# A change to a kernel

A Trainium2 kernel in raw Bass. Each change is traced through the code before it is run; then its result is given, and at the end why.

## The inputs

From the reference program:

~~~python
D_MODEL = 1024
BATCH = 1
SEQ = 256
DEPTH = 2
CONV_WIDTH = D_MODEL
CONV_K = 3
POOL_WIDTH = D_MODEL
POOL_GROUPS = 4
POOL_WINDOWS = (2, 4, 8, 16)
N_HEADS = 16
N_KV_HEADS = 4
HEAD_DIM = D_MODEL // N_HEADS
WINDOW = 128
BLOCK = 128
N_BUCKETS = 32
MAX_DISTANCE = 128
N_BRANCHES = 3
D_FF = -(-8 * D_MODEL // (3 * 256)) * 256
EPS = 1e-6
NEG_INF = -1e30
Q_WIDTH = N_HEADS * HEAD_DIM
KV_WIDTH = N_KV_HEADS * HEAD_DIM
IN_SIZES = (CONV_WIDTH, CONV_WIDTH, CONV_WIDTH, POOL_WIDTH, Q_WIDTH, KV_WIDTH, KV_WIDTH,
            D_MODEL, D_MODEL, D_MODEL)
IN_TOTAL = sum(IN_SIZES)
DEPTH_2 = 1
HG_HEADS = 4
HG_HD = 128
HG_WIDTH = HG_HEADS * HG_HD
HG_CHUNK = 64
NSA_HEADS = 8
NSA_KV_HEADS = 2
NSA_HD = 64
NSA_GROUP = NSA_HEADS // NSA_KV_HEADS
NSA_WIDTH = NSA_HEADS * NSA_HD
NSA_KV_WIDTH = NSA_KV_HEADS * NSA_HD
N_BRANCH = 3
CMP_BLOCK = 32
CMP_STRIDE = 16
CMP_HIDDEN = 256
SLC_BLOCK = 64
SLC_TOPK = 16
SLC_Q_CHUNK = 64
WIN = 512
WIN_Q_BLOCK = 128
ROPE_DIM = NSA_HD // 4
def setup_inputs(seed=0):
    out = dict(first_inputs(seed))
    for name, value in second_inputs(seed + 1).items():
        if name != "x":
            out[name + "_2"] = value
    return out
def setup_inputs(seed=0):
    import zlib
    import numpy as np
    out = dict(_drawn_inputs(seed))
    spreads = {}
    factors = {'pool_scale': 4.122,
     'attn_sink': 27.697,
     'g_ffn': 2.9,
     'g_final': 2.683,
     'norm1_g_2': 6.708,
     'hg_norm_g_2': 21.408,
     'q_norm_g_2': 91.269,
     'k_norm_g_2': 29.9,
     'pe_cmp_2': 200.0,
     'norm2_g_2': 19.899,
     'conv_b_2': 20.029}
    for name, (base, spread) in spreads.items():
        noise = np.random.default_rng([zlib.crc32(name.encode()), seed]).standard_normal(out[name].shape)
        drawn = base * np.exp(spread * noise) if base else spread * noise
        out[name] = __import__('jax').numpy.asarray(drawn.astype(out[name].dtype))
    for name, factor in factors.items():
        out[name] = (out[name] * factor).astype(out[name].dtype)
    return out
~~~

## The kernel

This version passes the check below. Parts that the changes do not touch are left out, as marked.

~~~python
from contextlib import ExitStack
import math
import numpy as np
import concourse.bass as bass
from concourse import mybir
F32 = mybir.dt.float32
F32R = mybir.dt.float32r
I32 = mybir.dt.int32
ALU = mybir.AluOpType
ACT = mybir.ActivationFunctionType
AX = mybir.AxisListType
P = 128
T = 256
NT = T // P
D = 1024
KT = D // P
L = 2
H1, KV1, HD = 16, 4, 64
PAIRS1 = H1 // 2
# ... lines 20 to 25 left out
FJ = FF // T
HELD = 2
EPS = 1e-6
# ... lines 29 to 35 stand in the diff
PI_LOW = 3.1415925
HG = 4
H2 = 8
NCMP = (T - 32) // 16 + 1
# ... lines 40 to 42 left out
PW = T + 2 * PADW
# ... lines 44 to 61 left out
assert all(len(steps) == ATT_STEPS for steps in ATT_LAYER)
# ... lines 63 to 65 left out
assert len(ADA_AT) == ADA_L
# ... lines 67 to 119 left out
    at, out = 0, {}
# ... lines 121 to 124 left out
PARAMS, NPARAM = columns(
    [("layer", L * 48), ("b_ada", 48), ("norm1", 8), ("norm2", 8),
     ("lb", 2 * HG), ("g_cols", 4), ("pe", 32), ("w_cmp2k", 256), ("w_cmp2v", 128),
     ("conv_w2", 132), ("conv_b2", 44), ("w_ng", KT * 24)])
# ... lines 129 to 132 left out
def kernel_body(nc, x_in, stream, ada, params, consts, masks, positions, rel_bias,
                      onehot, inv_count, sink, bias_rows, rows_in, c_in, norm_rows, out):
    with ExitStack() as ctx:
        def sb(name, shape, dt=F32):
            return ctx.enter_context(nc.sbuf_tensor(name, shape, dt))
        def sem(name):
            return ctx.enter_context(nc.semaphore(name))
# ... lines 140 to 154 left out
        prm = sb("prm", [P, NPARAM])
# ... lines 156 to 162 left out
        rel_bias_sb = sb("rel_bias_sb", [33, H1])
# ... lines 164 to 199 left out
        S1 = one(2, 2, T)
# ... lines 201 to 203 left out
        pads = one(3, 2 * PW)
# ... lines 205 to 215 left out
        def q_heads(j, odd):
            a = 4 * j % (H1 // 2) + odd
            return (q_first if j < 2 else q_last), slice(HD * odd, HD * (odd + 1)), \
                slice(HD * (1 - odd), HD * (2 - odd)), slice(a, a + 3, 2)
        onehot_sb = ao_first.rearrange("p a b -> p (a b)")[0:33, 0:512]
# ... lines 221 to 263 left out
        ang, turns, sinT, cosT = (two(NT, 8) for _ in range(4))
        q_ss, q_std, q_rec = (two(NT, NQ) for _ in range(3))
        k_ss, k_std, k_rec = (two(NT, NK) for _ in range(3))
        ho_ss, ho_dev, ho_rec = (two(NT, HG) for _ in range(3))
# ... lines 268 to 272 left out
        junk = arena[:, 0:KT * T].rearrange("p (a t) -> p a t", a=4)
        gate_sum, up_sum = S1[:, 1], stage
        conv_sum = arena[:, 8 * HG * T + 6 * T:8 * HG * T + 10 * T].rearrange("p (a b c) -> p a b c", a=2, b=2)
        moved = arena[:, D:D + 2 * T].rearrange("p (a t) -> p a t", a=2)
        junk2 = arena[:, 6 * KT * T:7 * KT * T].rearrange("p (a t) -> p a t", a=4)
        moved_tile = arena[:, 6144:6144 + NT * D].rearrange("p (n k t) -> p n k t", n=NT, k=KT)
# ... lines 279 to 288 left out
        bank = [psum[:, i, :] for i in range(8)]
        mod_dram = nc.dram_tensor("mod_rows", (2, D), F32, kind="Internal").ap()
        bias_dram = nc.dram_tensor("bias_by_distance", (H1 * SHIFTS * (SKEW + 1),), F32, kind="Internal").ap()
# ... lines 292 to 305 left out
        def prmc(name, a=0, n=None):
            at, w = PARAMS[name]
            return prm[:, at + a:at + (w if n is None else a + n)]
        def cc(name, a=0, n=None):
            at, w = CONSTS[name]
            return cst[:, at + a:at + (w if n is None else a + n)]
# ... lines 312 to 320 stand in the diff
                prmc("layer", 48 * l + 24, 24)
        w_loaded = [sem(f"w_loaded{i}") for i in range(RING)]
        small_loaded = sem("small_loaded")
        tables_in = sem("tables_in")
        bias_loaded = sem("bias_loaded")
        x_loaded = [sem("x_loaded0"), sem("x_loaded1")]
# ... lines 327 to 332 stand in the diff
        bias_out = sem("bias_out")
        bias_in = [sem(f"bias_in{g}") for g in range(H1 // BIAS_HEADS)]
# ... lines 335 to 339 left out
        x_ready = sem("x_ready")
# ... lines 341 to 345 left out
        h_ready = sem("h_ready")
# ... lines 347 to 497 left out
        def _(sp):
            w_, n_ = first_widths()
            sp.dma_start(x[:, 0, :], x_in[0:P, :]).then_inc(x_loaded[0], 16)
            sp.dma_start(ring[:, 0, 0:CHUNK // 2], stream[0][:, 0:CHUNK // 2]).then_inc(first_loaded, 16)
            sp.dma_start(x[:, 1, :], x_in[P:T, :]).then_inc(x_loaded[1], 16)
# ... lines 503 to 510 stand in the diff
            for dst, src in ((sinks[:, :], sink.partition_broadcast(P)),
                             (invc[:, :], inv_count.partition_broadcast(P))):
                sp.dma_start(dst, src).then_inc(small_loaded, 16)
            looped = AT[L, "c1v", 1] // RING * RING
            with sp.Fori(1, looped // RING) as it:
                for s in range(RING):
                    src = stream[it * RING + s]
                    sp.wait_ge(wl_ready, it * (2 * RING) + 2 * (s + 1 - RING))
                    sp.dma_start(ring[:, s, :], src).then_inc(w_loaded[s], 16)
            for g in range(looped, NCHUNKS):
                sp.wait_ge(wl_ready, 2 * (g - RING + 1))
                if STREAM[g - RING] in UNSPLIT:
                    sp.wait_ge(cmp_used, UNSPLIT.index(STREAM[g - RING]) // 2 + 1)
                sp.dma_start(ring[:, g % RING, :], stream[g]).then_inc(w_loaded[g % RING], 16)
            for i, q in enumerate(QUARTERS["rows"]):
                sp.wait_ge(out_ready, i + 1)
                sp.dma_start(out[q[0] * P:(q[0] + 1) * P, q[1] * 2 * T:(q[1] + 1) * 2 * T], x_quarter(q)) \
                    .then_inc(out_done, 16)
# ... lines 529 to 534 stand in the diff
                           by_distance.unsqueeze(1).broadcast_to([H1, SHIFTS, SKEW])).then_inc(bias_out, 16)
            pool.wait_ge(bias_out, 16)
            def bias_group(g):
# ... lines 538 to 553 left out
            for dst, src in ((rows_sb[:, :], rows_in.partition_broadcast(P)), (pair_mask[:, :], masks)):
                pool.dma_start(dst, src).then_inc(block2_loaded, 16)
# ... lines 556 to 568 left out
            pool.wait_ge(x_ready, 8 * L + 4)
# ... lines 570 to 580 left out
            for i in range(2):
                pool.wait_ge(*((x_scaled, NT) if i == 0 else (x_ready, 24)))
                pool.dma_start(gain[:, :], mod_dram[i].partition_broadcast(P)).then_inc(row_loaded, 16)
        @block.tensor
        def _(pe):
            def chunk(x, w, part):
                return split_of(x)[:, part, :].rearrange("p (k n) -> p k n", n=w)
# ... lines 588 to 591 left out
            def turn_tile(n, i, banks):
                for kt in range(KT):
                    if kt % 4 == 0:
                        pe.wait_ge(xs_ready, 4 * n + 2 * i + kt // 4 + 1)
                    mm = pe.transpose(bank[banks[kt // 4]][:, kt % 4 * P:(kt % 4 + 1) * P], xs[:, i, kt * P:(kt + 1) * P], ident)
                    if kt % 4 == 3:
                        mm.then_inc(tile_turned, 1)
# ... lines 599 to 606 stand in the diff
                    mm.then_inc(x_turned, 1)
            def product(out_, a, b, first, last):
                pe.matmul(out_, a[0], b[0], start=first, stop=False)
                pe.matmul(out_, a[0], b[1], start=False, stop=False)
                return pe.matmul(out_, a[1], b[0], start=False, stop=last)
            def project(b, c, rhs, ready={}, at=0, kts=KT, parts=(0, 1)):
                w = [chunk(c, T, part) for part in range(2)]
                to, cols = ([a(m) for m in range(2)] for a in (lambda m: bank[b][:, m * T:(m + 1) * T],
                                                               lambda m: slice(m * P, (m + 1) * P)))
                for m in parts:
                    for k in range(kts):
                        if m == parts[0] and k % 4 == 0:
                            high_wait(c, 1 if kts < KT else k // 4)
                        if m == parts[0] and k in ready:
                            pe.wait_ge(*ready[k])
                        for part in range(2):
                            pe.matmul(to[m], w[0][:, at + k, cols[m]], rhs[:, part, at + k, :],
                                      start=m == parts[0] and k + part == 0, stop=False)
                for m in parts:
                    for k in range(kts):
                        if m == parts[0] and k % 4 == 0:
                            split_wait(c, 1 if kts < KT else k // 4)
                        mm = pe.matmul(to[m], w[1][:, at + k, cols[m]], rhs[:, 0, at + k, :],
                                       start=False, stop=m == parts[-1] and k == kts - 1)
                return mm
            def project_both(b, c, parts=(0, 1), ready={}):
                w = [chunk(c, T, part) for part in range(2)]
                for m in parts:
                    for k in range(KT):
                        if m == 0 and k % 4 == 0:
                            high_wait(c, k // 4)
                        if m == 0 and k in ready:
                            pe.wait_ge(*ready[k])
                        pe.matmul(bank[b + m].rearrange("p (a t) -> p a t", a=2), w[0][:, k, m * P:(m + 1) * P], h[:, :, k, :],
                                  start=k == 0, stop=False)
                for m in parts:
                    for k in range(KT):
                        if m == 0 and k % 4 == 0:
                            split_wait(c, k // 4)
                        mm = pe.matmul(bank[b + m][:, T:2 * T], w[1][:, k, m * P:(m + 1) * P], h[:, 0, k, :],
                                       start=False, stop=k == KT - 1)
                return mm
            def tile_highs(b, c, i, half):
# ... lines 650 to 652 left out
                for m in range(2):
                    to = bank[b + m].rearrange("p (a t) -> p a t", a=2)[:, :, i * P:(i + 1) * P]
                    for k in range(4 * half, 4 * half + 4):
                        pe.matmul(to, w[:, k, m * P:(m + 1) * P], h[:, :, k, i * P:(i + 1) * P],
                                  start=i + k == 0, stop=False)
            def tile_lows(b, c, at, last):
                w = chunk(c, T, 1)
                for m in range(2):
                    for k in range(KT):
                        if m == 0 and k % 4 == 0:
                            split_wait(c, k // 4)
                        mm = pe.matmul(bank[b + m][:, T + at.start:T + at.stop], w[:, k, m * P:(m + 1) * P], h[:, 0, k, at],
                                       start=False, stop=last and k == KT - 1)
                return mm
            def project_rows(c, lhs, half, banks, ready={}, parts=(0, 1), ks=range(4)):
                k0 = 4 * half
                w = [chunk(c, 2 * T, part) for part in range(2)]
                for i in parts:
                    at = slice(i * P, (i + 1) * P)
                    for k in ks:
                        if i == parts[0] and k % 2 == 0:
                            high_wait(c, k // 2)
                        if i == parts[0] and k0 + k in ready:
                            pe.wait_ge(*ready[k0 + k])
                        for part in range(2):
                            pe.matmul(bank[banks[i]], lhs[:, part, k0 + k, at], w[0][:, k, :],
                                      start=k0 + k + part == 0, stop=False)
                for i in parts:
                    at = slice(i * P, (i + 1) * P)
                    for k in ks:
                        if i == parts[0] and k % 2 == 0:
                            split_wait(c, k // 2)
                        mm = pe.matmul(bank[banks[i]], lhs[:, 0, k0 + k, at], w[1][:, k, :],
                                       start=False, stop=k0 + k == KT - 1)
# ... lines 687 to 693 stand in the diff
                    for k in kts if 0 in weights else ():
                        if m == parts[0] and k % 4 == 0:
                            high_wait(c, k // 4)
# ... lines 697 to 707 stand in the diff
            def down(c, j, parts=(0, 1), ks=range(2), halves_=range(2), weights=(0, 1)):
                w = [chunk(c, D, part) for part in range(2)]
                def each(which, last):
                    for i in parts:
                        at = slice(i * P, (i + 1) * P)
                        for k in ks:
# ... lines 714 to 716 left out
                            for n in halves_:
                                cols = slice(n * 2 * T, (n + 1) * 2 * T)
                                for part in range(1 if which else 2):
                                    mm = pe.matmul(bank[4 + 2 * i + n], feed[:, part, place, at], w[which][:, k, cols],
                                                   start=j + k + part + which == 0, stop=last and j == FJ - 1 and k == 1)
                    return mm
                for which in weights:
                    mm = each(which, which == 1)
                return mm
            def two_token_jobs(names, bs, t, turned):
                (l, first), (_, second) = names
                rows_in_ = tile_rows(t)
                project_tokens(bs[0], (l, *first), (0,), ready=rows_in_)
                project_tokens(bs[1], (l, *second), (0,), range(4))
                turn_tile(t + 1, 1, turned)
                project_tokens(bs[1], (l, *second), (0,), range(4, KT))
                project_tokens(bs[0], (l, *first), (1,), ready=rows_in_).then_inc(job_done, 1)
                project_tokens(bs[1], (l, *second), (1,)).then_inc(job_done, 1)
# ... lines 735 to 739 left out
            for l in range(L):
                def scores(i):
# ... lines 742 to 746 left out
                    for hh in range(2):
                        head = 2 * p + hh
                        q_ = (q_first if head < H1 // 2 else q_last)[:, head % (H1 // 2), n * P:(n + 1) * P]
                        for part in range(2):
                            mm = pe.matmul(bank[4 + hh][:, 0:T], q_, k_pair[:, part, p // 2, :],
                                           start=part == 0, stop=part == 1)
                    mm.then_inc(s_done, 1)
                def turn(i):
# ... lines 755 to 759 left out
                    for hh in range(2):
                        for s in range(2):
                            mm = pe.transpose(bank[6][:, (2 * hh + s) * P:(2 * hh + s + 1) * P],
                                              S1[:, i % 2, hh, s * P:(s + 1) * P], ident)
                    mm.then_inc(pt_done, 1)
                def values(p):
# ... lines 766 to 768 left out
                    for hh in range(2):
                        for s in range(2):
                            mm = pe.matmul(bank[7][hh * HD:(hh + 1) * HD, 0:T],
                                           v1[:, s, p // 2 * HD:(p // 2 + 1) * HD], PT[:, hh, s, :],
# ... lines 773 to 781 stand in the diff
                    if name == "wo" and j % 2 == 0:
                        pe.wait_ge(*release(("wt", j + 1), l))
                    elif name in ("gate", "up"):
# ... lines 785 to 789 left out
                    if name == "kd":
                        if j == 0:
                            pe.wait_ge(act_evac, l * len(ACT_JOBS) + act_count(("k", 0)))
# ... lines 793 to 803 stand in the diff
                        if j == 0:
                            pe.wait_ge(yin_ready, l * 4 + 4)
                        mm = project(b, c, feed)
                    elif name == "wp":
                        pe.wait_ge(pm_ready, l * 4 + j + 1)
                        mm = project(b, c, feed, at=2 * j, kts=2)
# ... lines 810 to 873 left out
            def level(i):
# ... lines 875 to 881 left out
                for hd in range(HG):
                    for m in range(1 if last else 2):
                        tile = slice(m * P, (m + 1) * P)
                        if i == 0:
                            to, k_, q_ = bank[6 + hd // 2][:, (hd % 2 * 2 + m) * P:(hd % 2 * 2 + m + 1) * P], hk, hq[:, hd, tile]
                        else:
                            late = slice(hd * P, (hd + 1) * P) if last else slice((2 * hd + m) * P // 2, (2 * hd + m + 1) * P // 2)
                            to, k_, q_ = bank[6 + i % 2][:, late], hkh, hq_late[:, i % 2, late]
                        mm = pe.matmul(to, k_[:, hd, tile], q_, start=True, stop=True)
                mm.then_inc(level_done, 1)
            def rows(name, j, lhs, half, banks, ready={}, parts=(0, 1), ks=range(4)):
# ... lines 893 to 984 left out
            def scores2(q):
# ... lines 986 to 989 left out
                n, _, ps = unit2(2 * q)
# ... lines 991 to 1010 left out
            def values2(q):
                n, _, ps = unit2(2 * q)
# ... lines 1013 to 1170 left out
            for a in range(2):
                down(last, FJ - 1, (0,), halves_=(a,), weights=(0,))
            for a in range(2):
                down(last, FJ - 1, (0,), halves_=(a,), weights=(1,)).then_inc(down_used, 1)
            for a in range(2):
                down(last, FJ - 1, (1,), halves_=(a,)).then_inc(down_used, 1)
        @block.scalar
# ... lines 1178 to 1184 stand in the diff
                    if x in BEFORE:
                        act.wait_ge(*chunk_read(BEFORE[x]))
                if x == (0, "v", 0):
# ... lines 1188 to 1194 left out
            def square(k, order, i):
                q = QUARTERS[order][i]
                act.wait_ge(x_ready, 4 * k + i + 1)
                act.activation(junk[:, i], x_quarter(q), ACT.Square, accum_out=sum_sq[:, q[0], q[1]:q[1] + 1]) \
                    .then_inc(sq_ready, 1)
            def deviation(k, i):
                act.wait_ge(var_ready, 2 * k + i + 1)
                act.activation(dev[:, i:i + 1], var[:, i:i + 1], ACT.Sqrt, bias=eps_col, scale=1.0 / D).then_inc(std_ready, 1)
            def load_sqrt():
                act.activation(warm[:, 0:1], eps_col, ACT.Sqrt)
# ... lines 1205 to 1213 stand in the diff
                                             ACT.Copy, scale=g[:, kt:kt + 1])
                    ins.then_inc(t_high, 1)
            def tile_high_(t, i, banks):
# ... lines 1217 to 1220 left out
            def tile_moved(t, i, a, banks, g, shift):
                act.wait_ge(tile_turned, 4 * t + 2 * i + a + 1)
                for kt in range(4 * a, 4 * a + 4):
                    ins = act.activation(moved_tile[:, i, kt, :], bank[banks[a]][:, kt % 4 * P:(kt % 4 + 1) * P], ACT.Identity,
                                         bias=shift[:, kt:kt + 1], scale=g[:, kt:kt + 1])
                ins.then_inc(kt_moved, 1)
            act.wait_ge(x_ready, 4)
            def halves(b):
                return bank[b].rearrange("p (a b) -> p a b", a=2)
            for l in range(L):
                g_mix, g_ffn, _, _ = layer_params(l)
                if l == 0:
                    load_sqrt()
                    first_square(0)
# ... lines 1235 to 1246 stand in the diff
                    for hh in range(2):
                        act.activation(S1[:, i % 2, hh, :], S1[:, i % 2, hh, :], ACT.Exp, scale=-1.0,
                                       bias=nm[:, i % 2, hh:hh + 1], accum_out=rs[:, i % 2, hh:hh + 1])
# ... lines 1250 to 1260 left out
                for k, (name, j) in enumerate(LAYER_JOBS):
                    if name == "gate" and 2 <= j <= FJ - HELD:
                        next_high((l, "down", j - 2))
                    src = halves(k % 4)
# ... lines 1265 to 1271 left out
                    elif name in ("gate", "up") and j >= 1:
# ... lines 1273 to 1275 left out
                        if name == "gate":
                            next_high((l, name, j))
                            act.wait_ge(*release((name, j), l))
                            src = gate_sum
                    if (name, j) in GATES:
# ... lines 1281 to 1283 left out
                        act.activation(sig[:, i % 4], src, ACT.Tanh, scale=0.5) \
                            .then_inc(sig_ready if name == "gate" else act_evac, 1)
                    elif name == "q":
                        for odd in range(2):
                            q_, own, _, heads = q_heads(j, odd)
                            e = act.copy(q_[own, heads, :], src[own])
                        e.then_inc(q_high, 1)
                    elif name == "k":
                        for i in range(NT):
                            e = act.copy(k_twice[:, i], src[:, i, :].rearrange("p (h d) -> p h d", h=KV1).unsqueeze(2)
                                         .broadcast_to([P, KV1, 2, HD]))
                        e.then_inc(act_evac, 1)
                    elif name == "kd":
                        act.copy(k_pair[:, 0, 2 * j:2 * j + 2, :], src).then_inc(kd_high, 1)
                    elif name == "v":
# ... lines 1299 to 1305 stand in the diff
                            act.wait_ge(dve_evac, l * len(DVE_JOBS) + dve_count(("x", j - 1)))
                        act.copy(stage, src).then_inc(act_evac, 1)
                    elif name == "u":
                        if j >= 1:
                            act.wait_ge(pm_ready, l * 4 + j)
                        act.copy(padded[:, :, PADW:PADW + T], src).then_inc(act_evac, 1)
# ... lines 1312 to 1316 left out
                    if name == "wo" and j == 2:
                        square(2 * l + 1, "columns", 2)
                        deviation(2 * l + 1, 0)
# ... lines 1320 to 1322 left out
                        deviation(2 * l + 1, 1)
# ... lines 1324 to 1347 left out
                if l + 1 < L:
                    square(2 * l + 2, "rows", 0)
                    square(2 * l + 2, "rows", 1)
                    deviation(2 * l + 2, 0)
# ... lines 1352 to 1355 left out
                    deviation(2 * l + 2, 1)
# ... lines 1357 to 1398 left out
            def forget(j, b):
                job_wait("hf", j)
                pairs = slice(2 * j, 2 * j + 2)
                act.activation(hsig[:, pairs, :], halves(b), ACT.Sigmoid)
                act.activation(hk[:, pairs, :], halves(b), ACT.Sigmoid, scale=-1.0).then_inc(act_evac, 1)
            def queries(j, b):
                job_wait("hq", j)
                pairs = slice(2 * j, 2 * j + 2)
# ... lines 1407 to 1414 left out
            def hidden_gate(kv):
# ... lines 1416 to 1418 left out
                act.activation(hidg[:, kv], hidg[:, kv], ACT.Copy, scale=0.5, bias=0.5).then_inc(hid_sig, 1)
# ... lines 1420 to 1464 left out
            def keys_out():
                act.wait_ge(qk_turned, 2)
                for i in range(NT):
                    src, at = bank[2 + i].rearrange("p (a t) -> p a t", a=4), slice(i * P, (i + 1) * P)
# ... lines 1469 to 1622 left out
            deviation(5, 0)
# ... lines 1624 to 1627 left out
            deviation(5, 1)
# ... lines 1629 to 1657 left out
        def _(dve):
# ... lines 1659 to 1677 left out
            def split_value(dst, at, value):
                link(dve.tensor_copy(dst[:, 0, at], value))
                return low(dst[:, 1, at], value, dst[:, 0, at])
            dve.memset(eps_col, EPS).then_inc(x_ready, 1)
            dve.memset(padded, 0.0).then_inc(x_ready, 1)
            dve.memset(small[:, 57:58], 0.0).then_inc(x_ready, 1)
            dve.memset(small[:, 58:59], 0.0).then_inc(x_ready, 1)
            dve.wait_ge(x_ready, 4)
# ... lines 1686 to 1691 left out
            def first_square(i):
                dve.wait_ge(x_loaded[i], 16)
                link(dve.scalar_tensor_tensor(junk[:, 2 * i + 1], x[:, i, 2 * T:D], 1.0, x[:, i, 2 * T:D], ALU.mult, ALU.mult,
                                              accum_out=sum_sq[:, i, 1:2]))
            def first_variance(i):
                dve.wait_ge(sq_ready, 2 * i + 2)
# ... lines 1698 to 1708 stand in the diff
                        h[:, 0, kt, at].bitcast(F32), op1=ALU.subtract).then_inc(h_ready, 1)
            def scaled_tile(k, i):
                inverse(k, i)
                dve.wait_ge(gain_in, 16 * k)
                for a in range(2):
                    part = slice(a * 2 * T, (a + 1) * 2 * T)
                    stt(xs[:, i, part], x[:, i, part], inv_dev[:, i:i + 1], gain[:, part], op1=ALU.mult).then_inc(xs_ready, 1)
# ... lines 1716 to 1722 left out
            def add_quarter(q, b, scale=1.0):
                stt(x_quarter(q), bank[b], scale, x_quarter(q)).then_inc(x_ready, 1)
            for l in range(L):
                g_mix, g_ffn, p_scale, conv_w = layer_params(l)
                sink_sb = sinks[:, l * H1:(l + 1) * H1]
                if l == 0:
# ... lines 1729 to 1741 stand in the diff
                    u = i % 2
                    dve.wait_ge(s_done, l * UNITS1 + i + 1)
                    if i >= 2:
# ... lines 1745 to 1752 left out
                    for hh in range(2):
                        ins = dve.tensor_tensor_reduce(
                            S1[:, u, hh, :], bank[4 + hh][:, 0:T], bias_t[:, 2 * p + hh, k0:k0 + T], -HD ** -0.5,
                            minus_sinks[:, l * H1 + 2 * p + hh:l * H1 + 2 * p + hh + 1], ALU.add, ALU.min, nm[:, u, hh:hh + 1])
# ... lines 1757 to 1759 left out
                def softmax_out(i):
# ... lines 1761 to 1764 left out
                    for hh in range(2):
                        ins = dve.tensor_scalar(S1[:, u, hh, :], S1[:, u, hh, :], rd[:, u, hh:hh + 1], None, ALU.mult)
                    ins.then_inc(p_ready, 1)
                for k, (name, j) in enumerate(LAYER_JOBS):
# ... lines 1769 to 1772 left out
                    src = halves(k % 4)
# ... lines 1774 to 1782 left out
                    if name == "q":
                        dve.wait_ge(q_high, l * 4 + j + 1)
                        for odd in range(2):
                            q_, own, other, heads = q_heads(j, odd)
                            ins = low(q_[other, heads, :], src[own], q_[own, heads, :])
                        ins.then_inc(dve_evac, 1)
                    elif name == "kd":
                        dve.wait_ge(kd_high, l * 2 + j + 1)
                        low(k_pair[:, 1, pair, :], src, k_pair[:, 0, pair, :]).then_inc(dve_evac, 1)
                    if (name, j) == ("x", 0):
                        link(dve.memset(upad, 0.0))
                    if name == "x":
                        dve.wait_ge(act_evac, l * len(ACT_JOBS) + act_count(("c", j)))
                        dve.tensor_tensor(upad[:, :, 1:1 + T], src, stage, ALU.mult).then_inc(dve_evac, 1)
# ... lines 1797 to 1807 left out
                    elif name == "b":
                        if j >= 1:
                            dve.wait_ge(yin_ready, l * 4 + j)
                        dve.tensor_tensor(tmp, src, y1, ALU.mult).then_inc(dve_evac, 1)
# ... lines 1812 to 1835 left out
                    elif name == "wa":
                        i = GATES.index(("ga", j))
                        dve.wait_ge(act_evac, l * len(ACT_JOBS) + act_count(("ga", j)))
                        gated(merged[:, pair, :], sig[:, i % 4], src).then_inc(dve_evac, 1)
                    elif name == "wp":
                        i = GATES.index(("gp", j))
                        dve.wait_ge(act_evac, l * len(ACT_JOBS) + act_count(("gp", j)))
                        gated(tmp, sig[:, i % 4], src).then_inc(dve_evac, 1)
# ... lines 1844 to 1853 left out
                    elif name == "wt":
                        i = GATES.index(("gt", j))
                        dve.wait_ge(act_evac, l * len(ACT_JOBS) + act_count(("gt", j)))
                        gated(tmp, sig[:, i % 4], src).then_inc(dve_evac, 1)
# ... lines 1858 to 1881 left out
                    elif (name, j) == ("gate", 0):
                        dve.wait_ge(sig_ready, l * FJ + j + 1)
                        i = GATES.index((name, j))
                        gated(tmp, sig[:, i % 4], src).then_inc(dve_evac, 1)
# ... lines 1886 to 1889 left out
                    elif name == "up":
                        dve.wait_ge(dve_evac, l * len(DVE_JOBS) + dve_count(("gate", j)))
                        if j == 0:
                            stt(tmp, tmp, 0.5, src, op1=ALU.mult).then_inc(tok_ready, 1)
                            dve.wait_ge(tok_turned, l + 1)
                            split_value(feed, slice(0, 2), src).then_inc(act_ready, 1)
# ... lines 1896 to 1960 left out
            def final_in(i, a):
# ... lines 1962 to 1964 left out
                dve.wait_ge(x_ready, 16 + 2 * i + a + 1)
                dve.tensor_tensor(xs[:, i, a * 2 * T:(a + 1) * 2 * T], x_quarter(q), gain[:, a * 2 * T:(a + 1) * 2 * T],
                                  ALU.mult).then_inc(xg_ready, 1)
            def final_out(i):
# ... lines 1969 to 1982 left out
                for a in range(2):
                    part = slice(a * 2 * T, (a + 1) * 2 * T)
                    dve.tensor_scalar(xs[:, i, part], xs[:, i, part], inv2[:, one_], None, ALU.mult).then_inc(xs_ready, 1)
            def final_x(i):
                for a in range(2):
                    part = slice(a * 2 * T, (a + 1) * 2 * T)
                    ins = stt(x[:, i, part], x[:, i, part], inv_dev[:, i:i + 1], gain[:, part], op1=ALU.mult)
                ins.then_inc(x_scaled, 1)
            def final_moved(i, a):
                dve.wait_ge(tile_turned, 4 * (2 * L - 1) + 2 * i + a + 1)
                for k in range(4):
                    kt = 4 * a + k
# ... lines 1995 to 1997 left out
            def tile_split(n, i, a):
                if n == 1 or i == a:
                    dve.wait_ge(kt_moved, 2 * n + (i if n == 0 else 2 * i + a) + 1)
                kts, at = slice(4 * a, 4 * a + 4), slice(i * P, (i + 1) * P)
                value = moved_tile[:, i, kts, :]
                link(dve.tensor_copy(h[:, 0, kts, at], value))
                low(h[:, 1, kts, at], value, h[:, 0, kts, at]).then_inc(kt_ready, 1)
# ... lines 2005 to 2072 left out
            def level_blocks(i):
                pairs = blocks_of(hcum, i)
                return pairs, pairs[:, :, 0, 2 ** (i - 1) - 1:2 ** (i - 1)].broadcast_to([P, HG * T // 2 ** i, 2 ** (i - 1)])
            def key_exponent(i):
                pairs, block_end = level_blocks(i)
# ... lines 2078 to 2081 left out
                dve.tensor_tensor(blocks_of(hF, i)[:, :, 0, :], block_end, pairs[:, :, 0, :], ALU.subtract).then_inc(hdiff, 1)
# ... lines 2083 to 2089 left out
            def running_sum(i):
                pairs, block_end = level_blocks(i)
                dve.wait_ge(hexp_q, i)
                dve.wait_ge(hdiff, i)
                dve.tensor_tensor(pairs[:, :, 1, :], pairs[:, :, 1, :], block_end, ALU.add).then_inc(hcum_ready, 1)
# ... lines 2095 to 2119 left out
            def rope(at, count):
# ... lines 2121 to 2127 left out
                for b, op in ((0, ALU.subtract), (1, ALU.add)):
                    part = y[:, :, heads, 8 * b:8 * b + 8]
# ... lines 2130 to 2144 left out
            def hidden_value(kv):
# ... lines 2146 to 2150 left out
                for m in range(2):
                    src, gate = (a[:, m, :].rearrange("p (g n) -> p g n", g=2).unsqueeze(2).broadcast_to([P, 2, 4, NCMP])
# ... lines 2153 to 2155 left out
            def compressed_in():
                dve.wait_ge(cmp_scored, 1)
                src = bank[3][:, 0:NT * 8 * NCMP].rearrange("p (n j g c) -> p n g j c", n=NT, j=4, g=2)
# ... lines 2159 to 2372 left out
            def out_in(i, a, ready):
                dve.wait_ge(*ready)
                q, b = (i, a), 4 + 2 * a + i
                link(dve.tensor_tensor(bank[b], bank[b], gain[:, a * 2 * T:(a + 1) * 2 * T], ALU.mult))
                dve.tensor_tensor(x_quarter(q), x_quarter(q), bank[b], ALU.add).then_inc(x_ready, 1)
            def out_scaled(i):
                inverse(5, i)
                for a in range(2):
                    part = slice(a * 2 * T, (a + 1) * 2 * T)
                    dve.tensor_scalar(xs[:, i, part], x[:, i, part], inv_dev[:, i:i + 1], None, ALU.mult).then_inc(xs_ready, 1)
# ... lines 2383 to 2450 left out
def shape_constants():
    c = np.zeros((P, NCONST), np.float32)
    def put(name, a):
        at, w = CONSTS[name]
# ... lines 2455 to 2473 left out
    onehot = np.zeros((33, 512), np.float32)
    onehot[t5_bucket(rel), np.arange(512)] = 1.0
    onehot[32] = np.abs(rel) > WINDOW
# ... lines 2477 to 2482 left out
    return dict(consts=c, masks=masks, onehot=onehot, inv_count=(np.float32(1.0) / ends).reshape(-1),
                bias_rows=np.full((1, H1), NEG, np.float32))
# ... lines 2485 to 2494 left out
        parts = {"b": by_columns(w, 0, D), "c": by_columns(w, D, D), "x": by_columns(w, 2 * D, D),
                 "u": by_columns(w, 3 * D, D), "q": by_columns(w, 4 * D, D), "k": by_columns(w, 5 * D, T),
                 "v": by_columns(w, 5 * D + T, T), "ga": by_columns(w, 5 * D + 2 * T, D),
                 "gp": by_columns(w, 6 * D + 2 * T, D), "gt": by_columns(w, 7 * D + 2 * T, D),
                 "wa": by_columns(a["w_a_out"][l], 0, D), "wt": by_columns(a["w_attn_out"][l], 0, D),
                 "wo": by_quarters(a["w_o"][l]),
# ... lines 2501 to 2515 left out
    parts = {"hq": by_columns(w, 0, 512), "hf": by_columns(w, 512, 512), "hi": by_halves((1024, 512)),
             "hg": by_halves((1536, 512)), "nq": by_halves(*[(2048 + (h // 2 + h % 2 * 4) * HD, HD) for h in range(H2)]),
             "kk": by_halves((2560, P), (2816, P), (3072, P), (2688, P)),
             "vv": side((2944, P), (3200, P)),
             "c1k": by_rows_cmp(a["w_cmp1_2"][0, 0]), "c1v": by_rows_cmp(a["w_cmp1_2"][0, 1]),
             "out": [quarters[i] for i in (0, 2, 1, 3)], "fa": by_columns(a["w_up_2"][0], 0, FF),
# ... lines 2522 to 2528 left out
def lay_out_params(a):
    out = np.empty((P, NPARAM), np.float32)
    def put(name, v, at=0):
        c, _ = PARAMS[name]
# ... lines 2533 to 2577 left out
~~~

## The check

Each version is built for the chip and then run in the instruction-level simulator with its race detector on. The run must end, and the outputs must be finite and agree with the reference within bounds. A version can fail by a data race, a semaphore race, a deadlock, NaN or inf, wrong values, a read of memory that it has not written, or a refusal by the build. The simulator fills memory that was never written with NaN and refuses most reads of bytes that still belong to an earlier tile.

## Change 1, to the kernel above

~~~diff
--- before.py
+++ after.py
@@ -29,7 +29,7 @@
 NEG = -1e30
 CHUNK = 2048
 RING = 4
-FIRST_BANK = ((2, 3, 4, 5), (6, 7, 2, 3))
+FIRST_BANK = ((2, 3, 4, 5), (6, 2, 3, 4))
 F_MIN = 2.0 ** -63
 ROUND = 1.5 * 2.0 ** 23
 TWO_PI = (6.28125, float(np.float32(1.934051513671875e-3)), 2 * math.pi - 6.28125 - 1.934051513671875e-3)
@@ -312,9 +312,8 @@
         ident = cc("ident")
         def first_widths():
             at_, w_ = CONSTS["ident"]
-            n_ = L * 48
-            assert PARAMS["layer"] == (0, n_) and at_ == 0
-            return w_, n_
+            assert PARAMS["layer"] == (0, L * 48) and at_ == 0
+            return w_, P
         inv_diag = xs[:, :, 0:P]
         def layer_params(l):
             return prmc("layer", 48 * l, 8), prmc("layer", 48 * l + 8, 8), prmc("layer", 48 * l + 16, 8), \
@@ -327,6 +326,7 @@
         block2_loaded = sem("block2_loaded")
         first_loaded = sem("first_loaded")
         first_tables = sem("first_tables")
+        first_params = sem("first_params")
         ada_loaded = [sem("ada_loaded0"), sem("ada_loaded1")]
         bias_psum = sem("bias_psum")
         bias_sb = sem("bias_sb")
@@ -503,8 +503,6 @@
             sp.dma_start(ring[:, 0, CHUNK // 2:CHUNK], stream[0][:, CHUNK // 2:CHUNK]).then_inc(w_loaded[0], 16)
             for s in (1, 2):
                 sp.dma_start(ring[:, s, :], stream[s]).then_inc(w_loaded[s], 16)
-            for dst, src in ((rel_bias_sb[0:32, :], rel_bias), (rel_bias_sb[32:33, :], bias_rows), (onehot_sb, onehot)):
-                sp.dma_start(dst, src).then_inc(bias_loaded, 16)
             sp.dma_start(ring[:, 3, :], stream[3]).then_inc(w_loaded[3], 16)
             sp.dma_start(cst[:, w_:NCONST], consts[:, w_:NCONST]).then_inc(tables_in, 16)
             sp.dma_start(prm[:, n_:NPARAM], params[:, n_:NPARAM]).then_inc(tables_in, 16)
@@ -529,6 +527,9 @@
             sp.wait_ge(out_done, 64)
         @block.gpsimd
         def _(pool):
+            pool.wait_ge(x_loaded[0], 16)
+            for dst, src in ((rel_bias_sb[0:32, :], rel_bias), (rel_bias_sb[32:33, :], bias_rows), (onehot_sb, onehot)):
+                pool.dma_start(dst, src).then_inc(bias_loaded, 16)
             pool.wait_ge(bias_sb, 1)
             by_distance = S1.rearrange("p u h s -> p (u h s)")[0:H1, 0:SKEW]
             pool.dma_start(bias_dram.rearrange("(h q n) -> h q n", h=H1, q=SHIFTS)[:, :, 0:SKEW],
@@ -599,8 +600,8 @@
             def turn_first(i, pairs):
                 for c in pairs:
                     pe.wait_ge(xs_ready, 2 * i + 2)
-                    if i == 1 and c >= 2:
-                        pe.wait_ge(h_ready, 2 * c - 2)
+                    if i == 1 and c >= 1:
+                        pe.wait_ge(h_ready, 2 * c)
                     for kt in (2 * c, 2 * c + 1):
                         mm = pe.matmul(bank[FIRST_BANK[i][c]][:, kt % 2 * P:(kt % 2 + 1) * P], x[:, i, kt * P:(kt + 1) * P],
                                        inv_diag[:, i, :], start=True, stop=True)
@@ -687,7 +688,7 @@
                 return mm
             def pairs_of(semaphore, base):
                 return {2 * j: (semaphore, base + j + 1) for j in range(KT // 2)}
-            def project_tokens(b, c, parts=(0, 1), kts=range(KT), ready={}, weights=(0, 1)):
+            def project_tokens(b, c, parts=(0, 1), kts=range(KT), ready={}, weights=(0, 1), fresh=True):
                 w = [chunk(c, T, part) for part in range(2)]
                 for m in parts:
                     to, at = bank[b][:, m * T:(m + 1) * T], slice(m * P, (m + 1) * P)
@@ -697,11 +698,12 @@
                         if (m, k) in ready:
                             pe.wait_ge(*ready[m, k])
                         for part in range(2):
-                            pe.matmul(to, h[:, part, k, at], w[0][:, k, :], start=k + part == 0, stop=False)
+                            pe.matmul(to, h[:, part, k, at], w[0][:, k, :], start=fresh and k + part == 0, stop=False)
                     for k in kts if 1 in weights else ():
                         if m == parts[0] and k % 4 == 0:
                             split_wait(c, k // 4)
-                        mm = pe.matmul(to, h[:, 0, k, at], w[1][:, k, :], start=False, stop=k == KT - 1)
+                        mm = pe.matmul(to, h[:, 0, k, at], w[1][:, k, :], start=False,
+                                       stop=k == KT - 1 and (0 in weights or m == parts[-1]))
                 return mm if 1 in weights else None
             def tile_rows(t):
                 return {(i, 4 * a): (tile_ready, 4 * t + 2 * i + a + 1) for i in range(NT) for a in range(2)}
@@ -773,9 +775,6 @@
                                            start=(s == 0), stop=(s == 1))
                     mm.then_inc(pv_done, 1)
                 for k, (name, j) in enumerate(LAYER_JOBS):
-                    if k == 2 and l == 0:
-                        pe.wait_ge(bias_loaded, 48)
-                        pe.matmul(bank[4][0:H1, :], rel_bias_sb[:, :], onehot_sb, start=True, stop=True).then_inc(bias_psum, 1)
                     if k < 2 and l > 0:
                         continue
                     c = (l, name, 0 if name == "wp" else j)
@@ -793,11 +792,18 @@
                         mm = turn_pairs(b, lambda m, i: k_twice[:, i, 2 * j + m].rearrange("p a d -> p (a d)"))
                     elif name == "v":
                         pairs_in = {(i, 2 * c_): (h_ready, KT * i + 2 * c_ + 2) for i in range(NT) for c_ in range(4)}
+                        pe.wait_ge(x_ready, 2)
+                        for _ in range(3):
+                            pe.matmul(bank[0], pads[:, 0, 0:P], pads[:, 0, 0:2 * T], start=True, stop=True)
                         turn_first(0, range(4))
-                        project_tokens(b, c, (0,), ready=pairs_in, weights=(0,))
-                        turn_first(1, range(4))
-                        project_tokens(b, c, (0,), weights=(1,))
-                        mm = project_tokens(b, c, (1,), ready=pairs_in)
+                        project_tokens(b, c, (0,), range(4), ready=pairs_in, weights=(0,))
+                        pe.wait_ge(bias_loaded, 48)
+                        pe.matmul(bank[7][0:H1, :], rel_bias_sb[:, :], onehot_sb, start=True, stop=True).then_inc(bias_psum, 1)
+                        turn_first(1, range(2))
+                        project_tokens(b, c, (0,), range(4, KT), ready=pairs_in, weights=(0,))
+                        turn_first(1, range(2, 4))
+                        project_tokens(b, c, (1,), ready=pairs_in, weights=(0,), fresh=False)
+                        mm = project_tokens(b, c, weights=(1,))
                     elif name == "k":
                         mm = project_tokens(b, c)
                     elif name == "wa":
@@ -1178,7 +1184,7 @@
         def _(act):
             w_, n_ = first_widths()
             act.dma_start(cst[:, 0:w_], consts[:, 0:w_]).then_inc(first_tables, 16)
-            act.dma_start(prm[:, 0:n_], params[:, 0:n_]).then_inc(first_tables, 16)
+            act.dma_start(prm[:, 0:n_], params[:, 0:n_]).then_inc(first_params, 16)
             def split_high(x, halves_=(0, 1)):
                 if 0 in halves_:
                     act.wait_ge(*loaded(x))
@@ -1205,9 +1211,9 @@
             def first_square(i):
                 act.wait_ge(x_loaded[i], 16)
                 act.activation(junk[:, 2 * i], x[:, i, 0:2 * T], ACT.Square, accum_out=sum_sq[:, i, 0:1]).then_inc(sq_ready, 2)
-            def first_high(i, g):
+            def first_high(i, g, pairs):
                 at = slice(i * P, (i + 1) * P)
-                for c in range(4):
+                for c in pairs:
                     act.wait_ge(x_turned, 4 * i + c + 1)
                     for kt in (2 * c, 2 * c + 1):
                         ins = act.activation(h[:, 0, kt, at], bank[FIRST_BANK[i][c]][:, kt % 2 * P:(kt % 2 + 1) * P],
@@ -1235,12 +1241,13 @@
                     deviation(0, 0)
                     act.wait_ge(first_loaded, 16)
                     act.copy(split_of((0, "v", 0))[:, 0, 0:CHUNK // 2], ring[:, 0, 0:CHUNK // 2]).then_inc(wh_ready, 1)
-                    act.wait_ge(first_tables, 32)
-                    first_high(0, g_mix)
+                    act.wait_ge(first_params, 16)
+                    first_high(0, g_mix, (0, 1))
+                    first_square(1)
+                    first_high(0, g_mix, (2, 3))
+                    deviation(0, 1)
                     split_high((0, "v", 0), (1,))
-                    first_square(1)
-                    deviation(0, 1)
-                    first_high(1, g_mix)
+                    first_high(1, g_mix, range(4))
                     split_high((0, "k", 0))
                 def exps(i):
                     act.wait_ge(negmax, l * UNITS1 + i + 1)
@@ -1299,7 +1306,7 @@
                         act.copy(v1, src).then_inc(act_evac, 1)
                     if (l, name, j) == (0, "k", 0):
                         act.wait_ge(bias_psum, 1)
-                        act.activation(S1.rearrange("p u h s -> p (u h s)")[0:H1, 0:512], bank[4][0:H1, :], ACT.Copy,
+                        act.activation(S1.rearrange("p u h s -> p (u h s)")[0:H1, 0:512], bank[7][0:H1, :], ACT.Copy,
                                        scale=HD ** 0.5).then_inc(bias_sb, 1)
                     if name == "c":
                         if j >= 1:
@@ -1698,11 +1705,11 @@
                 dve.tensor_tensor(var[:, i:i + 1], sum_sq[:, i, 0:1], sum_sq[:, i, 1:2], ALU.add).then_inc(var_ready, 1)
             def first_inverse(i):
                 inverse(0, i)
-                dve.wait_ge(first_tables, 32)
+                dve.wait_ge(first_tables, 16)
                 dve.tensor_scalar(inv_diag[:, i, :], ident, inv_dev[:, i:i + 1], None, ALU.mult).then_inc(xs_ready, 2)
-            def first_low(i, g):
+            def first_low(i, g, pairs):
                 at = slice(i * P, (i + 1) * P)
-                for kt in range(KT):
+                for kt in (2 * c + a for c in pairs for a in range(2)):
                     if kt % 2 == 0:
                         dve.wait_ge(t_high, 4 * i + kt // 2 + 1)
                     stt(h[:, 1, kt, at], bank[FIRST_BANK[i][kt // 2]][:, kt % 2 * P:(kt % 2 + 1) * P], g[:, kt:kt + 1],
@@ -1729,13 +1736,14 @@
                     first_square(0)
                     first_variance(0)
                     first_inverse(0)
-                    first_low(0, g_mix)
+                    first_low(0, g_mix, (0, 1))
                     first_square(1)
                     first_variance(1)
+                    first_low(0, g_mix, (2, 3))
+                    first_inverse(1)
+                    first_low(1, g_mix, range(4))
                     split_low((0, "v", 0), 0)
-                    first_inverse(1)
                     split_low((0, "v", 0), 1)
-                    first_low(1, g_mix)
                     split_low((0, "k", 0))
                 def softmax_in(i):
                     p, n = divmod(i, NT)
~~~

### Trace

1. The diff, in order.
- `FIRST_BANK`: tile 1 moves from banks 6,7,2,3 to 6,2,3,4.
- `first_widths`: the `prm` split moves from column 96 to 128.
- New semaphore `first_params`.
- The three bias-table DMAs move from SP to Pool, behind `x_loaded[0]`.
- `turn_first`: new `h_ready` threshold for tile 1.
- `project_tokens`: new `fresh`, and a changed `stop`.
- The bias matmul moves from bank 4 at k == 2 to bank 7 inside job "v".
- Job "v": three warm-up matmuls on `pads` into bank 0, and a new interleave.
- ACT: `prm` DMA on `first_params`; `first_high` takes pairs; new order; bias copy reads bank 7.
- DVE: `first_tables` wait drops to 16; `first_low` takes pairs; new order.

2. Bank reuse in `turn_first(1, ...)`. For c=0 the bank is 6, new to both tiles. For c=1 it is bank 2, used by tile 0 pair 0 (kt 0,1). The wait is `h_ready >= 2`. `first_low` adds one per kt, so 2 means that kt 0 and 1 were read by DVE. DVE waited `t_high` first, so ACT had read them too. For c=2: bank 3, wait 4, kt 2,3 done. For c=3: bank 4, wait 6, kt 4,5 done. Each wait is exactly the needed count. Both `first_high` and `first_low` index `FIRST_BANK[i][...]`, so readers follow the new map.

3. Does the ACT/DVE/PE interleave form a cycle?
- PE: `x_ready >= 2` comes from DVE memsets made first. `turn_first(0)` needs `xs_ready >= 2` from `first_inverse(0)`; `x_turned` reaches 4.
- ACT: `first_high(0, (0,1))` gives `t_high` 2, then `first_square(1)` raises `sq_ready`, then pairs 2,3 give `t_high` 4.
- DVE: low pairs 0,1 give `h_ready` 4; `first_square(1)`; `first_variance(1)` waits `sq_ready` 4, raised by ACT's square of tile 1 without needing anything from DVE beyond tile 0. `var_ready` becomes 2, and low pairs 2,3 give `h_ready` 8.
- ACT `deviation(0, 1)` waits `var_ready` 2, satisfied. DVE `first_inverse(1)` then takes `xs_ready` to 4.
- PE turns tile 1 pairs 0,1 (`x_turned` 6), then projects k 4..7, which needs `high_wait(c, 1)`. ACT gives that in `split_high((0,"v",0), (1,))`, placed before `first_high(1)`. So ACT is not yet blocked on `x_turned` 7. No cycle.
- PE turns pairs 2,3 (`x_turned` 8), then waits `h_ready` 10..16 from `first_low(1)`, which needs only `t_high` 5..8.
- The low weights are needed only in the last call, and DVE's two `split_low` calls stand after `first_low(1)`, which needs no later PE work. It closes.

4. Accumulation bits in bank 0. The warm-up matmuls set all 512 columns. Part 0, k=0, has `start=fresh and k + part == 0`, true, and clears the whole bank's bits, as the PSUM page of the Trainium skill states, then columns 0:256 are set. The call with `range(4, KT)` never starts. Part 1 has `fresh=False`: its columns 256:512 have clear bits, so the k=0 high part overwrites and the rest add. A start there would have wiped part 0's bits before its low-weight products; `fresh=False` prevents it. The final call adds 8 products to each part, with `start=False`. Terms per part: h high and low times w high, plus h high times w low, all k. Same sum as before.
`stop`: in the final call, false for m=0 and true for m=1 at k=7. Callers with both weights have `0 in weights`, so theirs is unchanged; a one-part low-only call has m == parts[-1], also unchanged.

5. Does the warm-up read unwritten memory? It reads `pads[:, 0, 0:P]` and `pads[:, 0, 0:2 * T]`; width is 2*PW = 2*(T + 2*PADW), at least 512. The wait is for two increments: DVE memsets `eps_col`, then `padded`, each adding one in order on one engine. That covers the bytes if `padded` is `pads[:, 0]`. The defining lines are left out, but the shape [P, 2, PW] fits and the wait value selects precisely that memset. Output is 128 by 512, one bank. Overwrite of `padded` by ACT in job "u" follows later PE jobs, so the read is ordered first.

6. Bias tables. Could the Pool DMAs collide with anything? Destinations `rel_bias_sb` and `onehot_sb` (a view of `ao_first`) were filled by unguarded SP DMAs before, and now start later. PE waits `bias_loaded >= 48`, the full three increments, before reading. Pool's wait on `x_loaded[0]` depends only on SP's first DMA. `ao_first` is written from attention results, which need the bias round trip that begins with this matmul. Pool's following `bias_sb` wait depends on PE and ACT, neither of which needs Pool beyond these loads. No cycle.

7. Bank 7. The bias matmul writes 16 partitions by 512 there, and tile 1 no longer uses it. ACT waits `bias_psum` and reads bank 7. Next printed writer in layer 0 is `values`, which needs probabilities produced after ACT's `exps`, later on ACT's in-order queue than the copy. Banks 4 and 5 for `scores`: PE has passed `h_ready` 16, so tile 1 pair 3 in bank 4 and tile 0 pair 3 in bank 5 are read. Bank 6 for `turn` is covered by `h_ready` 10. Banks 2 and 3 for jobs k=2,3 likewise. Other users of the banks may be in lines left out.

8. Tables. `first_tables` now gets 16 from `cst`, and DVE waits 16 before `ident`. Do DVE's reads of `g` lack an order with the `prm` DMA? `first_low` waits `t_high`, raised by ACT after `act.wait_ge(first_params, 16)`; it is ordered through ACT. ACT itself no longer waits for `cst`, but its printed first work reads no `ident`; `x_turned` carries DVE's wait anyway. Does the moved split expose `b_ada` (columns 96..143)? Columns 96..127 now arrive under `first_params`, the rest under `tables_in`. A reader waiting only `tables_in` would need order with `first_params`: ACT waited directly, DVE via `t_high`, PE via `h_ready`. It closes for these engines. The assert holds with (0, 96), and SP's load starts at the same 128, so no gap.

9. Scratch. `first_square(1)` writes `junk[:, 2]` on ACT and `junk[:, 3]` on DVE, apart from tile 0's 0 and 1. `inv_diag[:, 1]` is distinct from `[:, 0]`, so DVE's write does not touch what PE read.

10. No fault was found. The riskiest new access is the accumulation of part 1 in bank 0 beside the open part 0, closed by `start=fresh and k + part == 0` with `fresh=False`; next is bank reuse, closed by `pe.wait_ge(h_ready, 2 * c)`. Residual risk lies in lines left out: the view of `padded`, and another user of bank 7. The forecast is a pass.

Verdict before the run: it passes the check (chance of passing: 86 in 100).

### Result

The version passed the check. It also gave the right result on a Trainium2 chip.

## Why change 1 passed

A near version failed with a semaphore race:

~~~text
SemaphoreRace: DVE (I-12458) waits for semaphore $111 first_tables >= 16, which can be met by Activation (I-10471) (incremented it to 16) and also by Activation (I-10472) (incremented it to 32): on hardware the wait may pass after either.
~~~

From that version to this one:

~~~diff
--- before.py
+++ after.py
@@ -327,4 +327,5 @@
         first_loaded = sem("first_loaded")
         first_tables = sem("first_tables")
+        first_params = sem("first_params")
         ada_loaded = [sem("ada_loaded0"), sem("ada_loaded1")]
         bias_psum = sem("bias_psum")
@@ -688,5 +689,5 @@
             def pairs_of(semaphore, base):
                 return {2 * j: (semaphore, base + j + 1) for j in range(KT // 2)}
-            def project_tokens(b, c, parts=(0, 1), kts=range(KT), ready={}, weights=(0, 1)):
+            def project_tokens(b, c, parts=(0, 1), kts=range(KT), ready={}, weights=(0, 1), fresh=True):
                 w = [chunk(c, T, part) for part in range(2)]
                 for m in parts:
@@ -698,9 +699,10 @@
                             pe.wait_ge(*ready[m, k])
                         for part in range(2):
-                            pe.matmul(to, h[:, part, k, at], w[0][:, k, :], start=k + part == 0, stop=False)
+                            pe.matmul(to, h[:, part, k, at], w[0][:, k, :], start=fresh and k + part == 0, stop=False)
                     for k in kts if 1 in weights else ():
                         if m == parts[0] and k % 4 == 0:
                             split_wait(c, k // 4)
-                        mm = pe.matmul(to, h[:, 0, k, at], w[1][:, k, :], start=False, stop=k == KT - 1)
+                        mm = pe.matmul(to, h[:, 0, k, at], w[1][:, k, :], start=False,
+                                       stop=k == KT - 1 and (0 in weights or m == parts[-1]))
                 return mm if 1 in weights else None
             def tile_rows(t):
@@ -801,5 +803,5 @@
                         project_tokens(b, c, (0,), range(4, KT), ready=pairs_in, weights=(0,))
                         turn_first(1, range(2, 4))
-                        project_tokens(b, c, (1,), ready=pairs_in, weights=(0,))
+                        project_tokens(b, c, (1,), ready=pairs_in, weights=(0,), fresh=False)
                         mm = project_tokens(b, c, weights=(1,))
                     elif name == "k":
@@ -1183,5 +1185,5 @@
             w_, n_ = first_widths()
             act.dma_start(cst[:, 0:w_], consts[:, 0:w_]).then_inc(first_tables, 16)
-            act.dma_start(prm[:, 0:n_], params[:, 0:n_]).then_inc(first_tables, 16)
+            act.dma_start(prm[:, 0:n_], params[:, 0:n_]).then_inc(first_params, 16)
             def split_high(x, halves_=(0, 1)):
                 if 0 in halves_:
@@ -1240,5 +1242,5 @@
                     act.wait_ge(first_loaded, 16)
                     act.copy(split_of((0, "v", 0))[:, 0, 0:CHUNK // 2], ring[:, 0, 0:CHUNK // 2]).then_inc(wh_ready, 1)
-                    act.wait_ge(first_tables, 32)
+                    act.wait_ge(first_params, 16)
                     first_high(0, g_mix, (0, 1))
                     first_square(1)
@@ -1704,5 +1706,5 @@
             def first_inverse(i):
                 inverse(0, i)
-                dve.wait_ge(first_tables, 16 * (i + 1))
+                dve.wait_ge(first_tables, 16)
                 dve.tensor_scalar(inv_diag[:, i, :], ident, inv_dev[:, i:i + 1], None, ALU.mult).then_inc(xs_ready, 2)
             def first_low(i, g, pairs):
~~~

The easiest place to break was the wait on the first tables. DVE now waits only for `ident`: `dve.wait_ge(first_tables, 16)`. That value is unambiguous only because the `prm` DMA counts elsewhere, `.then_inc(first_params, 16)`, which leaves `cst` as the one source of `first_tables`. In the near version both ACT DMAs incremented `first_tables`, and DVE waited `16 * (i + 1)`. The message says that `first_tables >= 16` can be met by I-10471 or by I-10472. The DMA page of the Trainium skill supports this: completion is not FIFO per issuing engine, so 16 could be reached, with some of the increments from `prm`, while `ident` had not fully landed. DVE's reads of `g` stay ordered through ACT's `act.wait_ge(first_params, 16)` and then `t_high`.

The second delicate place is bank 0. Part 1's high products begin while part 0 still awaits its low-weight products. By the skill's PSUM page a start there would clear part 0's bits over the whole bank, and part 0's next product would overwrite its sum. `start=fresh and k + part == 0` with `fresh=False` prevents that. The near version lacked it too, but its run stopped at the semaphore race, so no wrong values from it were shown.

The trace in hindsight. The forecast was right. Steps 4 and 8 decided it: step 4 closes the accumulation in bank 0, step 8 the split of `first_tables` and `first_params`. Recounted: `h_ready` thresholds 2, 4 and 6 match one increment per kt, and reach 16 after both tiles; `x_turned` reaches 4, 6, then 8; `var_ready` 2 needs `sq_ready` 4. Step 8 counts one DMA on `first_tables` but does not name the ambiguity of a shared count. Step 5 rested on the left-out definition of `padded`, and step 7 on left-out users of the banks. The pass settles both for the simulator, and the right result on the chip agrees with it.

To carry over. When a wait is lowered to cover only one of several DMAs on a shared semaphore, check that no other DMA can supply that count. When two accumulation groups in one PSUM bank and quadrant are interleaved, check that only the first starts.
